# A change to a kernel

A Trainium2 kernel in raw Bass. Each change is traced through the code before it is run; then its result is given, and at the end why.

## The inputs

From the reference program:

~~~python
D_MODEL = 1024
BATCH = 1
SEQ = 256
DEPTH = 2
N_MIXERS = 2
RET_QK_DIM = 256
RET_HEADS = D_MODEL // RET_QK_DIM
RET_V_DIM = 2 * RET_QK_DIM
RET_QK = RET_HEADS * RET_QK_DIM
RET_V = RET_HEADS * RET_V_DIM
RET_CHUNK = 128
ROPE_BASE = 10000.0
DILATED_PAIRS = ((128, 1), (512, 4), (2048, 16))
ATT_GROUPS = 3
ATT_HEAD_DIM = 64
ATT_HEADS = D_MODEL // ATT_HEAD_DIM
ATT_GROUP_W = ATT_HEADS * ATT_HEAD_DIM
BAND_BLOCK = 128
NUM_BUCKETS = 32
MAX_DISTANCE = 2048
D_FF = ((8 * D_MODEL + 3 * 256 - 1) // (3 * 256)) * 256
DEEPNORM_ALPHA = (2 * DEPTH) ** 0.25
DEEPNORM_BETA = (8 * DEPTH) ** -0.25
LN_EPS = 1e-5
GN_EPS = 1e-5
D_MIX = D_MODEL
ATT_HEADS_2 = 8
ATT_HD = 64
D_ATT = ATT_HEADS_2 * ATT_HD
D_CONV = 256
CONV_GROUPS = 4
CONV_K = 31
D_RNN = 256
RNN_BLOCKS = 4
RNN_BD = D_RNN // RNN_BLOCKS
RNN_CONV_K = 4
RG_C = 8.0
Q_BLOCK = 128
EPS = 1e-6
Q0, Q1 = 0, D_ATT
K0, K1 = Q1, Q1 + D_ATT
V0, V1 = K1, K1 + D_ATT
F0, F1 = V1, V1 + ATT_HEADS_2
R0, R1 = C1, C1 + D_RNN
def setup_inputs(seed=0):
    out = dict(first_inputs(seed))
    for name, value in second_inputs(seed + 1).items():
        if name != "x":
            out[name + "_2"] = value
    return out
def setup_inputs(seed=0):
    import zlib
    import numpy as np
    out = dict(_drawn_inputs(seed))
    spreads = {}
    factors = {'rel_bias': 2.99,
     'norm1_g_2': 4.299,
     'conv_dw_b_2': 11.632,
     'conv_ln_g_2': 42.876,
     'conv_ln_b_2': 44.051,
     'rg_conv_b_2': 2.8,
     'rg_b_r_2': 24.07,
     'rg_b_i_2': 8.0,
     'norm2_g_2': 29.693,
     'final_g_2': 35.296}
    for name, (base, spread) in spreads.items():
        noise = np.random.default_rng([zlib.crc32(name.encode()), seed]).standard_normal(out[name].shape)
        drawn = base * np.exp(spread * noise) if base else spread * noise
        out[name] = __import__('jax').numpy.asarray(drawn.astype(out[name].dtype))
    for name, factor in factors.items():
        out[name] = (out[name] * factor).astype(out[name].dtype)
    return out
~~~

## The kernel

This version passes the check below. Parts that the changes do not touch are left out, as marked.

~~~python
from contextlib import ExitStack
import numpy as np
import concourse.bass as bass
from concourse import mybir
F32 = mybir.dt.float32
F32R = mybir.dt.float32r
U32 = mybir.dt.uint32
ACT = mybir.ActivationFunctionType
ALU = mybir.AluOpType
AX = mybir.AxisListType.X
P = 128
T = 256
D = 1024
DB = D // P
TILE = 1024
NC_T = T // P
RH, RQ, RV = 4, 256, 512
RVB = RH * RV // P
FF = 2816
FU = FF // P // 2
# ... lines 21 to 23 left out
ALPHA = 4 ** 0.25
# ... lines 25 to 31 left out
FULL_ROWS, SHORT = 3, 4
# ... lines 33 to 36 left out
RET_V, RET_QK, RET_G, RET_O = 16, 16, 32, 48
FFN_TILES = 6 * FU
ATT_TILES = 80
# ... lines 40 to 42 left out
START = {"ret": 0, "ffn0": 64, "att": 64 + FFN_TILES, "ffn1": 64 + FFN_TILES + ATT_TILES}
# ... lines 44 to 46 left out
EV = {"ret": 0, "ffn0": 32, "att": 32 + 4 * FU, "ffn1": 32 + 4 * FU + 48}
# ... lines 48 to 51 left out
ATT_OUT = [(part, h) for h in range(2) for part in range(3)] + [(3, 0), (3, 1)]
PAIR = {"ret": 0, "ffn0": 8, "ffn1": 8 + FU, "b0": 8 + 2 * FU, "b1": 8 + 2 * FU + 64}
# ... lines 54 to 59 left out
V_CW, V_CB, V_CG, V_CN, V_RW, V_RB, V_BR, V_BI, V_LAM, V_BF, V_EPS1, V_EPS2 = \
    104, 228, 232, 236, 240, 256, 260, 264, 268, 272, 274, 275
NVEC = 276
def build(nc, stream, x_in, consts, ret_c, att_c, vecs, rg_w, keys, scratch, out):
    with ExitStack() as ctx:
        def sb(name, cols, dt=F32):
            return ctx.enter_context(nc.sbuf_tensor(name, [P, *cols], dt))
        def sem(name):
            return ctx.enter_context(nc.semaphore(name))
        arena = sb("arena", [32768])
        xr = sb("xr", [NC_T, D])
# ... lines 71 to 73 left out
        low = sb("wl", [4, DB, P], F32R)
        wl = [low[:, i, :, :] for i in range(4)]
        wh = [sb(f"wh{i}", [DB, P], F32R) for i in range(4)]
        mh, ml = sb("mh", [4, T], F32R), sb("ml", [4, T], F32R)
        cst = sb("cst", [NCONST])
        vec = sb("vec", [NVEC])
# ... lines 80 to 85 left out
        ps = ctx.enter_context(nc.psum_tensor("ps", [P, 8, 512], F32))
        ps_a, ps_t, ps_x = ps[:, 0:4, :], ps[:, 4:6, :], ps[:, 6:8, :]
        acc = ps_a.rearrange("p a (b t) -> p (a b) t", b=2)
# ... lines 89 to 101 left out
        zc, squares = ar(0, NC_T, D), ar(2048, D)
        ln_rows = ar(3072, 2, D)
        by_rstd, nst = ar(5120, NC_T, P), ar(5376, NC_T, 8)
        vec_rows = ar(6144, P)
        acc_rows = ps_a.rearrange("p (c h) n -> p c h n", c=NC_T)
        xr_halves = xr[:, :, :].rearrange("p c (h n) -> p c h n", h=2)
        zT = [ps[:, bank, at:at + T] for bank, at in
# ... lines 109 to 165 left out
        o_rows = ar(8192, NC_T, D)
        raw_ready = [sem(f"raw_ready{i}") for i in range(4)]
        w_hi, w_lo, mm_done, evac = sem("w_hi"), sem("w_lo"), sem("mm_done"), sem("evac")
        m_hi, m_lo = sem("m_hi"), sem("m_lo")
        const_in, vec_in, x_in_s, retc_in, attc_in = sem("const_in"), sem("vectors_in"), sem("x_in"), sem("retc_in"), sem("attc_in")
# ... lines 171 to 178 stand in the diff
        rope_mm, rope_done = sem("rope_mm"), sem("rope_done")
        r_s, r_sd, r_y, r_yg, r_sq, r_var, r_std, r_out = (
            sem(f"ret_{s}") for s in "scores decayed y gated squares var std out".split())
        f_mid = sem("ffn_mid")
        b_vec, b_vecc, b_store = sem("bias_vec"), sem("bias_vec_copied"), sem("bias_stored")
        b_in = [sem(f"bias_in{n}") for n in range(4)]
        a_shared, a_s1 = sem("att_scores_bank_shared"), sem("att_scores1")
        a_s, a_b, a_m1, a_m, a_e, a_p, a_t, a_tc, a_o, a_oc, a_hi, a_lo = (
            sem(f"att_{s}") for s in "scores biased max1 max exp probs turned turned_copied out out_copied hi lo".split())
        z_done, cum_done = sem("forget_z"), sem("forget_cum")
        z_abs, z_ln = sem("forget_abs"), sem("forget_ln")
        cv_y, cv_mean, cv_cen, cv_sq, cv_var, cv_std, cv_n, cv_o = (
            sem(f"conv_{s}") for s in "y mean centred squares var std normed out".split())
        bd_in, xc_done, rg_mm, rg_sig, rg_la, rg_exp, rg_m2, rg_mult, rg_o = (
            sem(s) for s in "bd_in rnn_x rnn_mm rnn_sigmoid rnn_log_a rnn_exp rnn_m2 rnn_mult rnn_out".split())
        sp_abs, sp_exp = sem("rate_abs"), sem("rate_exp")
        mask_in, rows_in = sem("mask_rounded"), sem("head_rows_in")
        cv_hi, cv_lo, rg_hi, rg_lo = sem("conv_hi"), sem("conv_lo"), sem("rnn_hi"), sem("rnn_lo")
        k_in, p_s, p_sc, pick_step, p_exp, p_e, p_t, p_tc = (
            sem(s) for s in "keys_in peer_scores peer_scores_copied peer_pick_step peer_exp "
            "peer_picked peer_turned peer_turned_copied".split())
        g_hot, g_gated = sem("peer_onehots"), sem("peer_gated_rows")
        g_mm, g_mul = sem("peer_gates"), sem("peer_weighted")
        g_put, g_late = sem("peer_gates_put"), sem("peer_late_weighted")
        o_ready, o_stored = sem("out_ready"), sem("out_stored")
        block = ctx.enter_context(nc.Block())
        NORMS = [("ln", "acc", V_LNG, V_LNB), ("ln", "acc", V_LNG + 8, V_LNB + 8),
                 ("ln", "acc", V_LNG + 16, V_LNB + 16), ("ln", "acc", V_LNG + 24, V_LNB + 24),
                 ("rms", None, V_N1, None), ("rms", "acc", V_N2, None),
                 ("rms", "acc", V_N1 + 8, None), ("rms", "acc", V_N2 + 8, None),
                 ("rms", "acc", V_FIN, None)]
# ... lines 210 to 219 stand in the diff
                sp.dma_start(raw[:, slot, :], stream[bass.ds(g, 1), :, :].rearrange("a p n -> p (a n)")) \
                    .then_inc(raw_ready[slot], 16)
            def rows_behind(b):
                n = b - START["att"]
# ... lines 224 to 229 left out
                if h == 0 and g == 0:
                    sp.wait_ge(b_store, 16)
                    sp.wait_ge(n_up, 4)
# ... lines 233 to 274 left out
            for name, end in (("b0", START["b1"]), ("b1", TILES)):
                g = START[name]
                one_by_one(g, [g + j for j in B_FIRST])
                in_parts(g + 7, value_parts(g + B_VALUES, 4))
# ... lines 279 to 284 stand in the diff
            pool.dma_start(vec[:, :], vecs).then_inc(vec_in, 16)
            pool.wait_ge(x_turned, 4)
            pool.dma_start(rc, ret_c).then_inc(retc_in, 16)
            def gains(k):
                pool.dma_start(ln_rows, bass.AP(norm_rows.tensor, 8 * k * P, [[0, P], [32 * P, 2], [1, D]])) \
                    .then_inc(ln_in, 16)
# ... lines 291 to 294 left out
            pool.wait_ge(n_up, 2)
            gains(1)
            pool.wait_ge(n_lo, split_before[1])
# ... lines 298 to 301 left out
            pool.wait_ge(n_up, 4)
            pool.wait_ge(a_b, AH)
            gains(2)
            pool.wait_ge(n_up, 6)
            gains(3)
            for k in range(2):
                pool.wait_ge(n_lo, split_before[5 + 2 * k])
                pool.dma_start(bd, rg_w[k]).then_inc(bd_in, 16)
                pool.wait_ge(n_lo, split_before[6 + 2 * k])
# ... lines 311 to 320 stand in the diff
            steps = [0]
            def link(ins):
                steps[0] = steps[0] + 1
                ins.then_inc(act_step, 1)
                act.wait_ge(act_step, steps[0])
            def hi(b, i=None, body=0):
                if i is None and b >= TILES:
                    return
                n = 0 if i is None else i
                act.wait_ge(raw_ready[b % 4], 16 * (b // 4 + 1) + n * (4 * body))
                if b >= 4:
                    act.wait_ge(mm_done, (b - 3) + n * body)
                A(wh[b % 4][:, :, :], raw[:, b % 4, :].rearrange("p (a b) -> p a b", a=DB), ACT.Copy) \
                    .then_inc(w_hi, 1)
            def evacuate(g, e, dst, func=ACT.Copy, i=None, body=0, ebody=0, scale=1.0, bias=None,
                         src=None, rows=P, back=False):
                n = 0 if i is None else i
                act.wait_ge(mm_done, g + 1 + n * body)
                src = ps_t[0:rows, e % 2, 0:T] if src is None else src
                if back:
                    src = src.rearrange("p (c t) -> p c t", c=NC_T)[:, :, ::-1]
# ... lines 342 to 352 left out
            def values(g0, n0, count, dst):
                for m in range(count):
                    hi(g0 + m + 2)
                    if m % 4 == 3:
                        n = m // 4
                        act.wait_ge(mm_done, g0 + m + 1)
# ... lines 359 to 362 left out
            def pair_hi(src, u, i=None, step=0, tile=0, body=0):
                n = 0 if i is None else i
                if tile:
# ... lines 366 to 388 stand in the diff
                    act.wait_ge(n_turned, split_before[k] + b + 1)
                    if kind == "ln":
                        A(xh[:, b, :], zT[b], ACT.Identity, bias=vec[:, bias + b:bias + b + 1]).then_inc(n_hi, 1)
                    else:
                        A(xh[:, b, :], zT[b], ACT.Copy, scale=vec[:, gain + b:gain + b + 1]).then_inc(n_hi, 1)
# ... lines 394 to 396 left out
            for g in range(4):
                act.wait_ge(x_turned, g + 1)
                A(xh[:, 2 * g:2 * g + 2, :], acc[:, 2 * g:2 * g + 2, :], ACT.Copy).then_inc(x_hi, 1)
# ... lines 400 to 419 left out
            def ret_std(h):
                act.wait_ge(r_var, h + 1)
                A(rstat[:, h % 2, 0, :], ps_x[:, 1, 0:T], ACT.Sqrt, bias=vec[:, V_EPS1:V_EPS1 + 1],
                  scale=1.0 / RV).then_inc(r_std, 1)
# ... lines 424 to 434 left out
            for j in range(12):
                hi(RET_O + j + 2)
                if j % 2:
                    u = j // 2 + 2
                    act.wait_ge(r_out, u // 2 + 1)
# ... lines 440 to 446 stand in the diff
                def a_tiles(g, e, u, i=None):
                    for j in range(4):
                        hi(g + j + 2, i, 12)
                        dst = (fg if j < 2 else fu)[:, u % 2, (j % 2) * T:(j % 2 + 1) * T]
                        evacuate(g + j, e + j, dst, ACT.Silu if j < 2 else ACT.Copy, i=i, body=12)
                def pair(u, tile, i=None):
                    n = 0 if i is None else i
                    act.wait_ge(f_mid, FU * k + u + 1 + n * 2)
# ... lines 455 to 457 left out
                with act.Fori(0, (FU - 1) // 2) as i:
                    A(unused, ones[:, 0:1], ACT.Silu)
                    for v in range(2):
                        b = g0 + 4 + 6 * v
                        a_tiles(b, e0 + 4 + 4 * v, v + 1, i)
                        hi(b + 4 + 2, i, 12)
# ... lines 464 to 470 stand in the diff
                hi(g + 2)
                if i % 2:
# ... lines 473 to 475 left out
            for i in range(6):
                att_tile(0, i)
                if i == 3:
                    act.wait_ge(b_vec, 1)
                    for g in range(G3):
                        A(bv[0:AH, g, :], ps_a[0:AH, g, 0:384], ACT.Copy).then_inc(b_vecc, 1)
            values(g0 + 6, 4, 24, av)
            def exps1(h):
                act.wait_ge(a_m1, h + 1)
                A(probs_at[h % 4][:, 0:768], probs_at[h % 4][:, 0:768], ACT.Exp, bias=ast[:, h % 2, 2:3],
                  accum_out=ast[:, h % 2, 4:5]).then_inc(act_step, 1)
                steps[0] += 1
            def exps0(h):
                act.wait_ge(a_m, h + 1)
                A(probs_at[h % 4][:, 768:1152], probs_at[h % 4][:, 768:1152], ACT.Exp, bias=ast[:, h % 2, 3:4],
                  accum_out=ast[:, h % 2, 5:6]).then_inc(a_e, 1)
            def turned(h):
# ... lines 493 to 535 left out
            hi(g0 + 77)
            turned(14)
            hi(g0 + 78)
            turned(15)
# ... lines 540 to 548 stand in the diff
                dsts = [(fz[0:H2, 0, :], ACT.Identity, {"bias": vec[0:H2, V_BF + k:V_BF + k + 1], "rows": H2})]
                dsts += [(ca[:, j, :], ACT.Copy, {}) for j in range(2)]
# ... lines 551 to 556 left out
                def exps2(h):
# ... lines 558 to 561 left out
                    A(p2[:, s, 0:256], ps[:, s, 0:256], ACT.Exp, bias=st2[:, s, 2:3],
                      accum_out=st2[:, s, 4:5]).then_inc(act_step, 1)
                    A(p2[:, s, 256:384], ps[:, s, 256:384], ACT.Exp, bias=st2[:, s, 3:4],
                      accum_out=st2[:, s, 5:6]).then_inc(a_e, 1)
# ... lines 566 to 575 left out
                for p in range(27):
# ... lines 577 to 587 left out
                    elif p == 5:
                        act.wait_ge(rg_mm, k + 1)
                        for b in range(2):
                            c = 2 * k + b
                            A(rr[:, b, :], ps_a[:, 0, b * T:(b + 1) * T], ACT.Sigmoid,
                              bias=vec[:, V_BR + c:V_BR + c + 1]).then_inc(rg_sig, 1)
                            A(ri[:, b, :], ps_a[:, 1, b * T:(b + 1) * T], ACT.Sigmoid,
                              bias=vec[:, V_BI + c:V_BI + c + 1]).then_inc(rg_sig, 1)
# ... lines 596 to 620 left out
                    elif p == 23:
                        act.wait_ge(cv_cen, k + 1)
                        A(csq, cy, ACT.Square).then_inc(cv_sq, 1)
                    elif p == 24:
                        act.wait_ge(cv_var, k + 1)
                        A(cstd[:, 0, :], ps_t[:, 1, 0:T], ACT.Sqrt, bias=vec[:, V_EPS2:V_EPS2 + 1],
                          scale=1.0 / 256).then_inc(cv_std, 1)
                    elif p == 25:
                        act.wait_ge(cv_n, k + 1)
                        for b in range(2):
                            c = 2 * k + b
                            A(o2[:, 4 + b, :], cy[:, b, :], ACT.Silu, scale=vec[:, V_CG + c:V_CG + c + 1],
# ... lines 633 to 639 stand in the diff
                        act.wait_ge(p_s, 8 * k + 2 * j + c + 1)
                        A(sc[:, 8 * c + 2 * j:8 * c + 2 * j + 2, :, :],
                          ps_a[:, (2 * j + c) % 4, :].rearrange("p (a b c) -> p a b c", a=2, b=2), ACT.Copy) \
# ... lines 643 to 668 left out
                def gate_rows(n):
# ... lines 670 to 672 left out
                    for j in range(4):
                        t = 4 * n + j
                        ins = A(gated[n % 3][:, j, :], oh[n % 2][:, j, :].bitcast(F32), ACT.Copy,
                                scale=gT[:, t:t + 1])
                    ins.then_inc(g_gated, 1)
                def late_hidden(n):
                    g, m, known = gu + U_FREE + n, U_FREE + n, min(4 * n, T)
                    act.wait_ge(mm_done, g + 1)
                    src = ps_t[:, (eu + m) % 2, 0:T]
# ... lines 682 to 695 left out
                gv, u0 = g0 + 173, PAIR[f"b{k}"]
# ... lines 697 to 708 left out
                with act.Fori(0, 31) as i:
                    for j in range(4):
                        hi(gv + j + 2, i, 4)
                        if j % 2:
                            u = j // 2 + 2
# ... lines 714 to 720 stand in the diff
            steps = [0]
            def link(ins, wait=True):
                steps[0] = steps[0] + 1
                ins.then_inc(dve_step, 1)
                if wait:
                    dve.wait_ge(dve_step, steps[0])
            def lo(b, i=None, body=0):
                if i is None and b >= TILES:
                    return
                n = 0 if i is None else i
                dve.wait_ge(w_hi, b + 1 + n * body)
                V.tensor_tensor(wl[b % 4][:, :, :], raw[:, b % 4, :].rearrange("p (a b) -> p a b", a=DB),
                                wh[b % 4][:, :, :].bitcast(F32), ALU.subtract).then_inc(w_lo, 1)
# ... lines 734 to 737 left out
            def pair_lo(src, u, i=None, step=0):
                n = 0 if i is None else i
                dve.wait_ge(m_hi, u + 1 + n * step)
# ... lines 741 to 765 stand in the diff
                    dve.wait_ge(n_mu, 2 * ln_before[k] + c + 1)
                    V.scalar_tensor_tensor(out=zc[:, c, :], in0=xr[:, c, :], scalar=nst[:, c, 1:2],
                                           in1=ln_rows[:, 0, :], op0=ALU.add, op1=ALU.mult).then_inc(n_zc, 1)
                def scaled(c):
                    dve.wait_ge(n_std, 2 * k + c + 1)
                    link(V.reciprocal(nst[:, c, 4:5], nst[:, c, 3:4]))
                    if split:
                        V.tensor_scalar(by_rstd[:, c, :], ident, nst[:, c, 4:5], None, ALU.mult).then_inc(n_by, 1)
# ... lines 774 to 803 stand in the diff
                        V.scalar_tensor_tensor(out=xl[:, b, :], in0=zT[b], scalar=vec[:, bias + b:bias + b + 1],
                                               in1=xh[:, b, :].bitcast(F32), op0=ALU.add, op1=ALU.subtract) \
                            .then_inc(n_lo, 1)
                    else:
# ... lines 808 to 815 stand in the diff
            lo(0)
            lo(1)
            dve.wait_ge(const_in, 16)
            dve.wait_ge(vec_in, 16)
            V.tensor_tensor(head_rows[:, :], ident[:, 0:H2], ident[:, 32:32 + H2], ALU.add).then_inc(rows_in, 1)
# ... lines 821 to 823 left out
            for g in range(4):
                dve.wait_ge(x_hi, g + 1)
                b = slice(2 * g, 2 * g + 2)
                V.tensor_tensor(xl[:, b, :], acc[:, b, :], xh[:, b, :].bitcast(F32), ALU.subtract).then_inc(x_lo, 1)
# ... lines 828 to 924 left out
            for j in range(12):
                lo(RET_O + j + 2)
                if j % 2:
                    u = j // 2 + 2
# ... lines 929 to 935 stand in the diff
                def mid(u, e, i=None):
                    n = 0 if i is None else i
# ... lines 938 to 945 left out
                with dve.Fori(0, (FU - 1) // 2) as i:
                    for v in range(2):
# ... lines 948 to 950 left out
                        mid(v + 1, e0 + 8 + 4 * v, i)
                        lo(b + 4 + 2, i, 12)
# ... lines 953 to 959 stand in the diff
            values(g0 + 6, 4, 24, av)
            def softmax_max(n, s, st, views):
                dve.wait_ge(a_s, n + 1)
                for c, v in enumerate(views):
# ... lines 964 to 993 left out
            def outs_lo(p):
                dve.wait_ge(a_hi, p + 1)
                high, low = (mh, ml) if p < 4 else (xh, xl)
# ... lines 997 to 1021 left out
            att_scale(15)
            lo(g0 + 77)
            outs_lo(6)
# ... lines 1025 to 1033 stand in the diff
                link(V.memset(cpad[:, :, 0:32], 0.0), wait=False)
                link(V.memset(xrp[:, :, 0:4], 0.0), wait=False)
                link(V.memset(decay_r.bitcast(F32), 0.0))
                n0 = AH + H2 * k
                z = [fz[0:H2, j, :] for j in range(6)]
                def short_taps(t):
                    for b in range(2):
                        w = V_RW + (2 * k + b) * RK + t
                        src = xrp[:, b, t + 1:t + 1 + T]
# ... lines 1043 to 1056 left out
                def taps(first, end, blocks=(0, 1)):
                    for t in range(first, end):
                        for b in blocks:
                            w = V_CW + (2 * k + b) * CK + t
                            src = cpad[:, b, t + 2:t + 2 + T]
# ... lines 1062 to 1077 left out
                def heads_lo(j):
                    dve.wait_ge(a_hi, DB + 4 * k + j + 1)
                    high, low = (mh[:, 1 + j, :], ml[:, 1 + j, :]) if j < 3 else (xh[:, 3, :], xl[:, 3, :])
# ... lines 1081 to 1165 left out
                V.scalar_tensor_tensor(out=cy, in0=ps_t[:, 0, 0:T].unsqueeze(1).to_broadcast([P, 2, T]),
                                       scalar=-1.0 / 256, in1=cy, op0=ALU.mult, op1=ALU.add).then_inc(cv_cen, 1)
                lo(g0 + 26)
                dve.wait_ge(cv_std, k + 1)
                link(V.reciprocal(cstd[:, 1, :], cstd[:, 0, :]))
                V.tensor_tensor(cy, cy, cstd[:, 1, :].unsqueeze(1).to_broadcast([P, 2, T]), ALU.mult) \
                    .then_inc(cv_n, 1)
# ... lines 1173 to 1179 stand in the diff
                    lo(g0 + 29 + q + 2)
                    at[0] += 1
                pick = [0]
# ... lines 1183 to 1188 left out
                split = 16 * FULL_ROWS
# ... lines 1190 to 1318 left out
                gv, u0 = g0 + 173, PAIR[f"b{k}"]
# ... lines 1320 to 1329 left out
                with dve.Fori(0, 31) as i:
                    for j in range(4):
                        lo(gv + j + 2, i, 4)
                        if j % 2:
                            u = j // 2 + 2
# ... lines 1335 to 1341 stand in the diff
            def passes(out_ap, parts_l, parts_r, first=True, last=True, skip=False):
                (lh, ll), (rh, rl) = parts_l, parts_r
                M(out_ap, lh, rh, start=first, stop=False, skip_group_check=skip)
                M(out_ap, lh, rl, start=False, stop=False, skip_group_check=skip)
                return M(out_ap, ll, rh, start=False, stop=last, skip_group_check=skip)
            def wait_tile(b, i, body):
                pe.wait_ge(w_lo, b + 1 + (0 if i is None else i * body))
# ... lines 1349 to 1354 stand in the diff
                for c in range(DB):
                    if norm is not None:
# ... lines 1357 to 1362 stand in the diff
                pe.wait_ge(m_lo, u + 1 + (0 if i is None else i * ustep))
                s = 2 * (u % 2) + j
                for c in range(NC_T):
                    t = slice(c * P, (c + 1) * P)
                    for h in range(2):
                        ins = passes(ps_a[:, 2 * c + h, :], (mh[:, s, t], ml[:, s, t]),
                                     (wh[b % 4][:, 4 * h:4 * h + 4, :].rearrange("p a b -> p (a b)"),
# ... lines 1370 to 1390 stand in the diff
                for kb in range(2):
                    high, low = mixed(2 * part + kb)
                    for c in range(NC_T):
                        t = slice(c * P, (c + 1) * P)
                        ins = passes(ps_a[:, 2 * c + h, :], (high[:, t], low[:, t]),
                                     (wh[b % 4][:, kb:DB:2, :], wl[b % 4][:, kb:DB:2, :]),
# ... lines 1397 to 1414 stand in the diff
                        tile(g0 + j, e0 + j, i, 4, 4)
            def values(g0, n0, count):
                for m in range(count):
# ... lines 1418 to 1424 left out
                    for kb in range(2):
                        for c in range(NC_T):
                            d, t = 2 * (m % 4) + kb, slice(c * P, (c + 1) * P)
                            ins = passes(ps_a[:, 2 * (n % 2) + c, :], (xh[:, d, t], xl[:, d, t]),
                                         (wh[b % 4][:, kb:DB:2, :], wl[b % 4][:, kb:DB:2, :]),
                                         d == 0, d == DB - 1, skip=True)
                    ins.then_inc(mm_done, 1)
            def all_values(n):
# ... lines 1433 to 1451 stand in the diff
                for c in range(NC_T):
                    ins = nc.tensor.transpose(acc[:, b, c * P:(c + 1) * P], xr[:, c, b * P:(b + 1) * P], ident)
                if b % 2:
                    ins.then_inc(x_turned, 1)
            pe.wait_ge(vec_in, 16)
            nc.tensor.transpose(ps_x[0:104, 0, 0:P], vec[:, 0:104], ident).then_inc(rows_in_vec, 1)
# ... lines 1458 to 1516 left out
            tile_b(RET_O + 2, 1, 0)
            tile_b(RET_O + 3, 1, 1)
            with pe.Fori(0, 2) as i:
# ... lines 1520 to 1527 stand in the diff
                g0, e0, u0 = START[name], EV[name], PAIR[name]
                for j in range(4):
                    tile_a(g0 + j, e0 + j, norm=2 * k if j == 0 else None)
                for v in range(2):
                    b = g0 + 4 + 6 * v
                    for j in range(4):
# ... lines 1534 to 1547 stand in the diff
            for i in range(6):
                tile_a(g0 + i, e0 + i, norm=1 if i == 0 else None)
# ... lines 1550 to 1621 left out
            def att_out(j):
                part, h = ATT_OUT[j]
# ... lines 1624 to 1657 left out
            for k in range(2):
# ... lines 1659 to 1810 left out
                gv, u0 = g0 + 173, PAIR[f"b{k}"]
                for j in range(4):
                    tile_b(gv + j, u0 + j // 2, j % 2, first=(j == 0))
                with pe.Fori(0, 30) as i:
# ... lines 1815 to 1822 stand in the diff
    c = np.zeros((P, NCONST), np.float32)
    p = np.arange(P)
# ... lines 1825 to 1860 left out
def kernel(**inputs):
# ... lines 1862 to 1867 left out
    at = [0]
# ... lines 1869 to 1934 left out
~~~

## The check

Each version is built for the chip and then run in the instruction-level simulator with its race detector on. The run must end, and the outputs must be finite and agree with the reference within bounds. A version can fail by a data race, a semaphore race, a deadlock, NaN or inf, wrong values, a read of memory that it has not written, or a refusal by the build. The simulator fills memory that was never written with NaN and refuses most reads of bytes that still belong to an earlier tile.

## Change 1, to the kernel above

~~~diff
--- before.py
+++ after.py
@@ -171,8 +171,8 @@
         x_turned, x_hi, x_lo = sem("x_turned"), sem("x_hi"), sem("x_lo")
         v_rows = [sem(f"value_rows{c}") for c in range(NC_T)]
         dve_step, act_step = sem("dve_step"), sem("act_step")
-        n_acc0, n_row, n_mu, n_zc, n_std, n_by, n_turned, n_hi, n_lo, n_up = (
-            sem(f"norm_{s}") for s in "first_chunk residual mean centred std diagonal turned "
+        n_acc0, n_half, n_row, n_mu, n_zc, n_std, n_by, n_turned, n_hi, n_lo, n_up = (
+            sem(f"norm_{s}") for s in "first_chunk second_chunk_half residual mean centred std diagonal turned "
             "hi lo updated".split())
         rows_in_vec, rows_copied, rows_stored, ln_in = (
             sem(f"norm_rows_{s}") for s in "turned copied stored loaded".split())
@@ -210,10 +210,11 @@
         split_before = [8 * sum(j not in (3, 8) for j in range(k)) for k in range(10)]
         ln_before = [sum(m == "ln" for m, *_ in NORMS[:k]) for k in range(10)]
         acc_before = [sum(src == "acc" for _, src, _, _ in NORMS[:k]) for k in range(10)]
-        row_before = [2 * sum(src is not None for _, src, _, _ in NORMS[:k]) for k in range(10)]
+        row_before = [3 * sum(src is not None for _, src, _, _ in NORMS[:k]) for k in range(10)]
         def acc_tiles(k):
             return [START["ffn0"], START["att"], START["ffn1"], START["b0"], 0,
                     START["b0"] + 29, START["b1"], START["b1"] + 29, TILES][k]
+        OUT_PIECES = [(0, 0, D), (1, 0, D // 2), (1, D // 2, D)]
         @block.sync
         def _(sp):
             def load(slot, g):
@@ -279,6 +280,10 @@
                 one_by_one(g + 11, [g + j for j in B_REST])
                 in_parts(g + 21, out_parts(g + 21, B_PARTS))
                 in_order(g + 29, end)
+            for n, (c, a, z) in enumerate(OUT_PIECES):
+                sp.wait_ge(o_ready, n + 1)
+                sp.dma_start(out[c * P:(c + 1) * P, a:z], o_rows[:, c, a:z]).then_inc(o_stored, 16)
+            sp.wait_ge(o_stored, 16 * len(OUT_PIECES))
         @block.gpsimd
         def _(pool):
             pool.dma_start(xr[:, :, :], x_in.rearrange("(c p) d -> p c d", p=P)).then_inc(x_in_s, 16)
@@ -311,10 +316,6 @@
                 pool.dma_start(pk, keys[k]).then_inc(k_in, 16)
             pool.wait_ge(m_lo, PAIR["b1"] + 10)
             pool.dma_start(ln_rows[:, 0, :], bass.AP(norm_rows.tensor, V_FIN * P, [[0, P], [1, D]])).then_inc(ln_in, 16)
-            for c in range(NC_T):
-                pool.wait_ge(o_ready, c + 1)
-                pool.dma_start(out[c * P:(c + 1) * P, :], o_rows[:, c, :]).then_inc(o_stored, 16)
-            pool.wait_ge(o_stored, 32)
         @block.scalar
         def _(act):
             A = nc.scalar.activation
@@ -366,23 +367,34 @@
                     act.wait_ge(mm_done, tile + n * body)
                 s = 2 * (u % 2)
                 A(mh[:, s:s + 2, :], src, ACT.Copy).then_inc(m_hi, 1)
-            def norm(k, nxt=None):
+            def norm(k, nxt=None, before=0, after=0):
                 kind, source, gain, bias = NORMS[k]
-                eps = V_EPS1 if kind == "ln" else V_EPS2
+                eps = vec[:, V_EPS1:V_EPS1 + 1] if kind == "ln" else vec[:, V_EPS2:V_EPS2 + 1]
                 A(unused, ones[:, 0:1], ACT.Sqrt)
+                for n in range(before):
+                    hi(nxt + n)
                 for c in range(NC_T):
                     if kind == "ln":
                         act.wait_ge(n_mu, 2 * ln_before[k] + c + 1)
+                        link(A(squares, xr[:, c, :], ACT.Square, accum_out=nst[:, c, 2:3], bias=nst[:, c, 1:2]))
                     elif source is None:
                         act.wait_ge(n_up, 2 * ln_before[k - 1] + c + 1)
+                        link(A(squares, xr[:, c, :], ACT.Square, accum_out=nst[:, c, 2:3]))
+                    elif c == 0:
+                        act.wait_ge(n_row, row_before[k] + 1)
+                        link(A(squares, xr[:, c, :], ACT.Square, accum_out=nst[:, c, 2:3]))
                     else:
-                        act.wait_ge(n_row, row_before[k] + c + 1)
-                    centre = {"bias": nst[:, c, 1:2]} if kind == "ln" else {}
-                    link(A(squares, xr[:, c, :], ACT.Square, accum_out=nst[:, c, 2:3], **centre))
-                    A(nst[:, c, 3:4], nst[:, c, 2:3], ACT.Sqrt, bias=vec[:, eps:eps + 1], scale=1.0 / D) \
-                        .then_inc(n_std, 1)
-                    if nxt is not None:
-                        hi(nxt + c)
+                        act.wait_ge(n_row, row_before[k] + 2)
+                        link(A(squares[:, 0:512], xr_halves[:, 1, 0, :], ACT.Square, accum_out=nst[:, 1, 5:6]))
+                        link(A(nst[:, 1, 6:7], nst[:, 1, 5:6], ACT.Identity, bias=eps, scale=1.0 / D))
+                        act.wait_ge(n_row, row_before[k] + 3)
+                        link(A(squares[:, 512:D], xr_halves[:, 1, 1, :], ACT.Square, accum_out=nst[:, 1, 2:3]))
+                        eps = nst[:, 1, 6:7]
+                    A(nst[:, c, 3:4], nst[:, c, 2:3], ACT.Sqrt, bias=eps, scale=1.0 / D).then_inc(n_std, 1)
+                    if c == 0 and k == 4:
+                        hi(nxt + 1)
+                for n in range(before, before + after):
+                    hi(nxt + n)
                 if k in (3, 8):
                     return
                 for b in range(DB):
@@ -440,7 +452,7 @@
                     pair_hi(ry[:, 2 * u:2 * u + 2, :], u, tile=RET_O + j + 1)
             for j in range(12, 14):
                 hi(RET_O + j + 2)
-            norm(0, START["ffn0"])
+            norm(0, START["ffn0"], 1, 1)
             def ffn(k):
                 name = f"ffn{k}"
                 g0, e0, u0 = START[name], EV[name], PAIR[name]
@@ -464,7 +476,7 @@
                         pair(v + 1, b, i)
                         hi(b + 5 + 2, i, 12)
             ffn(0)
-            norm(1, START["att"])
+            norm(1, START["att"], 1, 1)
             g0, e0 = START["att"], EV["att"]
             def att_tile(p, i):
                 g, m = g0 + (24 + 6 * p if p else 0) + i, 8 * (i // 2) + p
@@ -540,9 +552,9 @@
             hi(g0 + 79)
             outs(7)
             outs_hi(7)
-            norm(2, START["ffn1"])
+            norm(2, START["ffn1"], 1, 1)
             ffn(1)
-            norm(3)
+            norm(3, START["b0"], 1)
             norm(4, START["b0"])
             for k in range(2):
                 g0, e0 = START[f"b{k}"], EV[f"b{k}"]
@@ -633,7 +645,7 @@
                               bias=vec[:, V_CN + c:V_CN + c + 1]).then_inc(cv_o, 1)
                         act.wait_ge(cv_o, 2 * k + 2)
                         A(xh[:, 4:6, :], o2[:, 4:6, :], ACT.Copy).then_inc(cv_hi, 1)
-                norm(5 + 2 * k, g0 + 29)
+                norm(5 + 2 * k, g0 + 29, 2)
                 gu, eu = g0 + 45, e0 + 33
                 def keys_scored(j):
                     for c in range(NC_T):
@@ -714,7 +726,10 @@
                             pair_hi(hid[:, bass.ds(i * 4 + 2 * u, 2), :], u0 + u, i, 2, gv + j + 1, 4)
                 for j in range(124, 126):
                     hi(gv + j + 2)
-                norm(6 + 2 * k, START["b1"] if k == 0 else None)
+                if k == 0:
+                    norm(6, START["b1"], 1, 1)
+                else:
+                    norm(8)
         @block.vector
         def _(dve):
             V = nc.vector
@@ -741,25 +756,32 @@
                 s = 2 * (u % 2)
                 V.tensor_tensor(ml[:, s:s + 2, :], src, mh[:, s:s + 2, :].bitcast(F32), ALU.subtract) \
                     .then_inc(m_lo, 1)
-            def residual(k, c):
-                ln = NORMS[k][0] == "ln"
-                total = {"accum_out": nst[:, c, 0:1]} if ln else {}
-                return V.scalar_tensor_tensor(out=xr_halves[:, c, :, :], in0=xr_halves[:, c, :, :],
-                                              scalar=ALPHA if ln else 1.0, in1=acc_rows[:, c, :, :],
-                                              op0=ALU.mult, op1=ALU.add, **total)
-            def norm(k, nxt=None):
+            def residual(k, c, halves):
+                ln, h = NORMS[k][0] == "ln", slice(halves[0], halves[-1] + 1)
+                at = 5 if halves == (1,) else 0
+                total = {"accum_out": nst[:, c, at:at + 1]} if ln else {}
+                V.scalar_tensor_tensor(out=xr_halves[:, c, h, :], in0=xr_halves[:, c, h, :],
+                                       scalar=ALPHA if ln else 1.0, in1=acc_rows[:, c, h, :],
+                                       op0=ALU.mult, op1=ALU.add, **total).then_inc(n_row, 1)
+            def norm(k, nxt=None, before=0, after=0, first_sum=None):
                 kind, source, gain, bias = NORMS[k]
                 ln, split = kind == "ln", k not in (3, 8)
-                def chunk_row(c):
-                    if source == "acc":
-                        if c == 0:
-                            dve.wait_ge(n_acc0, acc_before[k] + 1)
-                        else:
-                            dve.wait_ge(mm_done, acc_tiles(k))
-                        residual(k, c).then_inc(n_row, 1)
+                def row0():
+                    dve.wait_ge(n_acc0, acc_before[k] + 1)
+                    residual(k, 0, (0, 1))
                     if ln:
-                        dve.wait_ge(n_row, row_before[k] + c + 1)
-                        V.tensor_scalar(nst[:, c, 1:2], nst[:, c, 0:1], -1.0 / D, None, ALU.mult).then_inc(n_mu, 1)
+                        dve.wait_ge(n_row, row_before[k] + 1)
+                        V.tensor_scalar(nst[:, 0, 1:2], nst[:, 0, 0:1], -1.0 / D, None, ALU.mult).then_inc(n_mu, 1)
+                def row1_half():
+                    dve.wait_ge(n_half, acc_before[k] + 1)
+                    residual(k, 1, (0,))
+                def row1():
+                    dve.wait_ge(mm_done, acc_tiles(k))
+                    residual(k, 1, (1,))
+                    if ln:
+                        dve.wait_ge(n_row, row_before[k] + 3)
+                        V.tensor_scalar(nst[:, 1, 1:2], nst[:, 1, 0:1], nst[:, 1, 5:6], -1.0 / D,
+                                        ALU.add, ALU.mult).then_inc(n_mu, 1)
                 def centred(c):
                     if c == 0:
                         dve.wait_ge(ln_in, 16 * (ln_before[k] + 1))
@@ -774,30 +796,38 @@
                 def updated(c):
                     V.scalar_tensor_tensor(out=xr[:, c, :], in0=zc[:, c, :], scalar=nst[:, c, 4:5],
                                            in1=ln_rows[:, 1, :], op0=ALU.mult, op1=ALU.add).then_inc(n_up, 1)
-                chunk_row(0)
-                if ln:
-                    centred(0)
-                chunk_row(1)
-                scaled(0)
-                if k == 3:
-                    updated(0)
-                elif k == 8:
-                    dve.wait_ge(ln_in, 16 * 5)
-                    V.scalar_tensor_tensor(out=o_rows[:, 0, :], in0=xr[:, 0, :], scalar=nst[:, 0, 4:5],
-                                           in1=ln_rows[:, 0, :], op0=ALU.mult, op1=ALU.mult).then_inc(o_ready, 1)
-                if ln:
-                    centred(1)
-                elif split:
-                    lo(nxt)
-                scaled(1)
-                if k == 3:
-                    updated(1)
-                elif k == 8:
-                    V.scalar_tensor_tensor(out=o_rows[:, 1, :], in0=xr[:, 1, :], scalar=nst[:, 1, 4:5],
-                                           in1=ln_rows[:, 0, :], op0=ALU.mult, op1=ALU.mult).then_inc(o_ready, 1)
+                def out_piece(c, a, z):
+                    V.scalar_tensor_tensor(out=o_rows[:, c, a:z], in0=xr[:, c, a:z], scalar=nst[:, c, 4:5],
+                                           in1=ln_rows[:, 0, a:z], op0=ALU.mult, op1=ALU.mult).then_inc(o_ready, 1)
+                for n in range(before):
+                    lo(nxt + n)
+                if source is None:
+                    scaled(0)
+                    lo(nxt + 1)
+                    scaled(1)
+                else:
+                    row0()
+                    if ln:
+                        centred(0)
+                    row1_half()
+                    if k != 2:
+                        scaled(0)
+                    row1()
+                    if k == 2:
+                        scaled(0)
+                    elif k == 3:
+                        updated(0)
+                    if ln:
+                        centred(1)
+                    scaled(1)
+                    if k == 3:
+                        updated(1)
+                    elif k == 8:
+                        dve.wait_ge(ln_in, 16 * 5)
+                        for piece in OUT_PIECES[1:] + OUT_PIECES[:1]:
+                            out_piece(*piece)
                 if not split:
                     return
-                lo(nxt if ln else nxt + 1)
                 for b in range(DB):
                     dve.wait_ge(n_hi, split_before[k] + b + 1)
                     if ln:
@@ -808,8 +838,9 @@
                         V.scalar_tensor_tensor(out=xl[:, b, :], in0=zT[b], scalar=vec[:, gain + b:gain + b + 1],
                                                in1=xh[:, b, :].bitcast(F32), op0=ALU.mult, op1=ALU.subtract) \
                             .then_inc(n_lo, 1)
+                for n in range(before, before + after):
+                    lo(nxt + n)
                 if ln:
-                    lo(nxt + 1)
                     for c in range(NC_T):
                         lo(nxt + 2 + c)
                         updated(c)
@@ -929,7 +960,7 @@
                     pair_lo(ry[:, 2 * u:2 * u + 2, :], u)
             for j in range(12, 14):
                 lo(RET_O + j + 2)
-            norm(0, START["ffn0"])
+            norm(0, START["ffn0"], 1, 1)
             def ffn(k):
                 name = f"ffn{k}"
                 g0, e0, u0 = START[name], EV[name], PAIR[name]
@@ -953,7 +984,7 @@
                         rest(v + 1, i)
                         lo(b + 5 + 2, i, 12)
             ffn(0)
-            norm(1, START["att"])
+            norm(1, START["att"], 1, 1)
             g0, e0 = START["att"], EV["att"]
             for i in range(2, 6):
                 lo(g0 + i + 2)
@@ -1025,9 +1056,9 @@
             lo(g0 + 78)
             lo(g0 + 79)
             outs_lo(7)
-            norm(2, START["ffn1"])
+            norm(2, START["ffn1"], 1, 1)
             ffn(1)
-            norm(3)
+            norm(3, START["b0"], 1)
             norm(4, START["b0"])
             for k in range(2):
                 g0, e0 = START[f"b{k}"], EV[f"b{k}"]
@@ -1173,7 +1204,7 @@
                 lo(g0 + 27)
                 mixed_lo(cv_hi, cv_lo, 4)
                 lo(g0 + 28)
-                norm(5 + 2 * k, g0 + 29)
+                norm(5 + 2 * k, g0 + 29, 2)
                 gu = g0 + 45
                 at = [0]
                 for q in range(6):
@@ -1335,7 +1366,10 @@
                             pair_lo(hid[:, bass.ds(i * 4 + 2 * u, 2), :], u0 + u, i, 2)
                 for j in range(124, 126):
                     lo(gv + j + 2)
-                norm(6 + 2 * k, START["b1"] if k == 0 else None)
+                if k == 0:
+                    norm(6, START["b1"], 1, 1)
+                else:
+                    norm(8)
         @block.tensor
         def _(pe):
             M = nc.tensor.matmul
@@ -1349,6 +1383,12 @@
             def wait_free(e, i, ebody):
                 if e >= 2:
                     pe.wait_ge(evac, e - 1 + (0 if i is None else i * ebody))
+            def turn(k, c, b):
+                src = zc if NORMS[k][0] == "ln" else xr
+                ins = M(zT[b][:, c * P:(c + 1) * P], src[:, c, b * P:(b + 1) * P], by_rstd[:, c, :],
+                        start=True, stop=True)
+                if c == 1:
+                    ins.then_inc(n_turned, 1)
             def tile_a(b, e, i=None, body=0, ebody=0, norm=None):
                 wait_tile(b, i, body)
                 wait_free(e, i, ebody)
@@ -1357,6 +1397,8 @@
                         pe.wait_ge(n_lo, split_before[norm] + c + 1)
                     ins = passes(ps_t[:, e % 2, 0:T], (wh[b % 4][:, c, :], wl[b % 4][:, c, :]),
                                  (xh[:, c, :], xl[:, c, :]), c == 0, c == DB - 1)
+                    if norm is not None and c < 2:
+                        turn(norm, 1, 6 + c)
                 ins.then_inc(mm_done, 1)
             def tile_b(b, u, j, first=False, last=False, i=None, body=0, ustep=0):
                 wait_tile(b, i, body)
@@ -1370,21 +1412,26 @@
                                       wl[b % 4][:, 4 * h:4 * h + 4, :].rearrange("p a b -> p (a b)")),
                                      first, last, skip=True)
                 ins.then_inc(mm_done, 1)
-            def last_pair(b, u):
-                wait_tile(b, None, 0)
-                pe.wait_ge(m_lo, u + 1)
-                for j, c, h in ((0, 0, 0), (0, 0, 1), (0, 1, 0), (1, 0, 0), (1, 0, 1), (0, 1, 1), (1, 1, 0), (1, 1, 1)):
+            def last_tiles(b, slots):
+                def block(n, c, h):
+                    u, j = slots[n]
                     t = slice(c * P, (c + 1) * P)
-                    s, w = 2 * (u % 2) + j, (b + j) % 4
-                    if (j, c, h) == (1, 0, 0):
-                        wait_tile(b + 1, None, 0)
-                    ins = passes(ps_a[:, 2 * c + h, :], (mh[:, s, t], ml[:, s, t]),
-                                 (wh[w][:, 4 * h:4 * h + 4, :].rearrange("p a b -> p (a b)"),
-                                  wl[w][:, 4 * h:4 * h + 4, :].rearrange("p a b -> p (a b)")),
-                                 False, j == 1, skip=True)
-                    if (j, c, h) == (1, 0, 1):
-                        ins.then_inc(n_acc0, 1)
-                ins.then_inc(mm_done, 2)
+                    s, w = 2 * (u % 2) + j, (b + n) % 4
+                    return passes(ps_a[:, 2 * c + h, :], (mh[:, s, t], ml[:, s, t]),
+                                  (wh[w][:, 4 * h:4 * h + 4, :].rearrange("p a b -> p (a b)"),
+                                   wl[w][:, 4 * h:4 * h + 4, :].rearrange("p a b -> p (a b)")),
+                                  False, n == len(slots) - 1, skip=True)
+                for n, (u, j) in enumerate(slots):
+                    wait_tile(b + n, None, 0)
+                    pe.wait_ge(m_lo, u + 1)
+                    block(n, 0, 0)
+                    ins = block(n, 0, 1)
+                ins.then_inc(n_acc0, 1)
+                for n in range(len(slots)):
+                    ins = block(n, 1, 0)
+                ins.then_inc(n_half, 1)
+                for n in range(len(slots)):
+                    block(n, 1, 1).then_inc(mm_done, 1)
             def out_part(b, first, h, part, mixed, wait_part):
                 wait_tile(b, None, 0)
                 wait_part(part)
@@ -1397,18 +1444,20 @@
                                      first and kb == 0, False, skip=True)
                 ins.then_inc(mm_done, 1)
             def last_parts(b, part, mixed, wait_part):
+                def block(c, h):
+                    t, w = slice(c * P, (c + 1) * P), (b + h) % 4
+                    for kb in range(2):
+                        high, low = mixed(2 * part + kb)
+                        ins = passes(ps_a[:, 2 * c + h, :], (high[:, t], low[:, t]),
+                                     (wh[w][:, kb:DB:2, :], wl[w][:, kb:DB:2, :]), False, kb == 1, skip=True)
+                    return ins
                 wait_tile(b, None, 0)
                 wait_part(part)
-                for h, c, kb in ((0, 0, 0), (0, 0, 1), (0, 1, 0), (1, 0, 0), (1, 0, 1), (0, 1, 1), (1, 1, 0), (1, 1, 1)):
-                    high, low = mixed(2 * part + kb)
-                    t, w = slice(c * P, (c + 1) * P), (b + h) % 4
-                    if (h, c, kb) == (1, 0, 0):
-                        wait_tile(b + 1, None, 0)
-                    ins = passes(ps_a[:, 2 * c + h, :], (high[:, t], low[:, t]),
-                                 (wh[w][:, kb:DB:2, :], wl[w][:, kb:DB:2, :]), False, kb == 1, skip=True)
-                    if (h, c, kb) == (1, 0, 1):
-                        ins.then_inc(n_acc0, 1)
-                ins.then_inc(mm_done, 2)
+                block(0, 0)
+                wait_tile(b + 1, None, 0)
+                block(0, 1).then_inc(n_acc0, 1)
+                block(1, 0).then_inc(n_half, 1)
+                block(1, 1).then_inc(mm_done, 2)
             def run(tile, g0, e0, count):
                 with pe.Fori(0, count // 4) as i:
                     for j in range(4):
@@ -1433,19 +1482,15 @@
                 for c in range(NC_T):
                     pe.wait_ge(v_rows[c], n)
             def norm(k):
-                kind = NORMS[k][0]
-                src = zc if kind == "ln" else xr
+                kind, source = NORMS[k][0], NORMS[k][1]
                 for c in range(NC_T):
                     pe.wait_ge(n_by, split_before[k] // 4 + c + 1)
                     if kind == "ln":
                         pe.wait_ge(n_zc, 2 * ln_before[k] + c + 1)
-                    for b in range(DB):
-                        if c == 1 and b >= 6:
-                            pe.wait_ge(n_lo, split_before[k] + b - 5)
-                        ins = M(zT[b][:, c * P:(c + 1) * P], src[:, c, b * P:(b + 1) * P], by_rstd[:, c, :],
-                                start=True, stop=True)
-                        if c == 1:
-                            ins.then_inc(n_turned, 1)
+                    for b in (0, 1, 4, 5, 6, 7, 2, 3) if c == 0 else range(6):
+                        if (c, b) == (0, 2) and source is not None:
+                            pe.wait_ge(n_row, row_before[k] + 3)
+                        turn(k, c, b)
             pe.wait_ge(const_in, 16)
             pe.wait_ge(x_in_s, 16)
             for b in range(DB):
@@ -1520,8 +1565,7 @@
                 for j in range(4):
                     tile_b(RET_O + 4 + j, 2 + j // 2, j % 2, i=i, body=4, ustep=2)
             tile_b(RET_O + 12, 6, 0)
-            tile_b(RET_O + 13, 6, 1)
-            last_pair(RET_O + 14, 7)
+            last_tiles(RET_O + 13, [(6, 1), (7, 0), (7, 1)])
             norm(0)
             def ffn(k):
                 name = f"ffn{k}"
@@ -1534,14 +1578,21 @@
                         tile_a(b + j, e0 + 4 + 4 * v + j)
                     for j in range(2):
                         tile_b(b + 4 + j, u0 + v, j, first=(v == 0 and j == 0))
-                with pe.Fori(0, (FU - 1) // 2 - 1) as i:
+                with pe.Fori(0, (FU - 1) // 2 - 2) as i:
                     for v in range(2):
                         b = g0 + 16 + 6 * v
                         for j in range(4):
                             tile_a(b + j, e0 + 12 + 4 * v + j, i, 12, 8)
                         for j in range(2):
                             tile_b(b + 4 + j, u0 + 2 + v, j, i=i, body=12, ustep=2)
-                last_pair(g0 + FFN_TILES - 2, u0 + FU - 1)
+                for v in range(2):
+                    u = FU - 3 + v
+                    b, e = g0 + 6 * u + 4, e0 + 4 * u + 4
+                    for j in range(4):
+                        tile_a(b + j, e + j)
+                    for j in range(2 - v):
+                        tile_b(b + 4 + j, u0 + u, j)
+                last_tiles(g0 + FFN_TILES - 3, [(u0 + FU - 2, 1), (u0 + FU - 1, 0), (u0 + FU - 1, 1)])
             ffn(0)
             norm(1)
             g0, e0 = START["att"], EV["att"]
@@ -1815,8 +1866,7 @@
                     for j in range(4):
                         tile_b(gv + 4 + j, u0 + 2 + j // 2, j % 2, i=i, body=4, ustep=2)
                 tile_b(gv + 124, u0 + 62, 0)
-                tile_b(gv + 125, u0 + 62, 1)
-                last_pair(gv + 126, u0 + 63)
+                last_tiles(gv + 125, [(u0 + 62, 1), (u0 + 63, 0), (u0 + 63, 1)])
                 if k == 0:
                     norm(6)
 def constants():
~~~

### Trace

1. The hunks, in order.
- Semaphores: `n_half` is new, with name "second_chunk_half".
- `row_before` goes from 2 to 3 per norm with a source. `OUT_PIECES` is new.
- Sync now stores `o_rows` to `out` in three pieces. The two-piece pool stores go.
- ACT `norm`: `before`/`after` prefetches, half-row squares, `nst` columns 5 and 6, and new call arguments.
- DVE `residual`/`norm`: chunk 1 is taken in halves, `scaled(0)` moves, the `lo` calls move, and `out_piece` writes `o_rows`.
- PE: `turn`; `tile_a` issues turns 6 and 7; `last_tiles` replaces `last_pair`; `last_parts` is reordered; `norm` has a new block order.
- PE ffn: the Fori is one trip shorter, with a hand-unrolled tail. The ret and values tails use three final tiles.

2. Counts of `n_row`. `residual` increments it once per call: `row0`, `row1_half`, `row1`. That is 3 per norm whose source is not None, matching `row_before`. In an LN norm, `nst[:, 1, 1:2]` is made after `dve.wait_ge(n_row, row_before[k] + 3)`, from `nst[:, 1, 0:1]` (half 0) and `nst[:, 1, 5:6]` (half 1, since `at = 5 if halves == (1,)`). (s0 + s5)·(-1/D) is the negated mean. This closes.

3. RMS statistics on ACT. For chunk 1 the wait at +2 covers half 0. Its sum goes to column 5, and `Identity` with scale 1/D and bias eps goes to column 6. The wait at +3 covers half 1, whose sum goes to column 2. Sqrt(col2/D + col6) is the wanted value. Each intermediate passes through `link`. `nst` has 8 columns, so 5 and 6 are inside it. `eps` is rebound only in the last trip, c = 1.

4. Ffn tile numbering. FU = 2816/128/2 = 11. The prologue covers tiles 0..15. The Fori has (10//2) - 2 = 3 trips and covers 16..51, units 2..7. The tail has u = 8 with b = 52..57 and e = e0+36, equal to e0+12+8·3. Then u = 9 has b = 58..61 and tile 62 (`range(2 - v)`). `last_tiles(g0 + 63, ...)` takes 63, 64 and 65. FFN_TILES is 66, so every tile is met once. For ret, 12 is followed by 13..15; for values, 124 by 125..127.

5. Can holding back three `mm_done` increments deadlock? In ffn, `hi(g0+65)` needs `mm_done` g0+62, reached by tile 61. `hi(nxt)` with nxt = g0+66 needs g0+63, reached by tile 62, before `last_tiles`. `hi(nxt+1)` needs g0+64, which comes from `block(0, 1, 1)`, and ACT asks for it only after the statistics. The pair for unit 10 waits for `mm_done` g0+58, before the tail. Values: `pair_hi` for u = 63 waits for gv+124, after tile 123. With `before=2` at g0+29, `hi(g0+30)` needs g0+27, given by tile g0+26 ahead of a two-tile `last_parts`. No cycle shows.

6. PSUM banks in the tails. `last_tiles` finishes banks 0 and 1, increments `n_acc0`, finishes bank 2 for every tile, increments `n_half`, then writes bank 3. DVE reads banks 0 and 1 after `n_acc0`, bank 2 after `n_half`, and bank 3 after `mm_done`. The Trainium skill's PSUM page makes a shared bank and quadrant at one time a collision; none is shared here. `last_parts` gives the same order 0, 1, 2, 3.

7. Early transposes. `n_by` for chunk 0 can now come before `row1` reads bank 3. PE writes blocks 0, 1, 4, 5, 6, 7 and then waits for `n_row` +3 before block 2. The bank list of `zT` is left out, so which blocks lie in bank 3 cannot be read; the order suits blocks 2 and 3 there. Blocks 6 and 7 of chunk 1 now follow the `n_lo` +1 and +2 waits in `tile_a`, the same waits as the old `split_before[k] + b - 5`. `n_turned` totals 6 + 2 = 8. The first tile of norms 0, 1 and 2 passes `norm=`; the block-b calls are left out.

8. Moved `hi`/`lo`. For k = 4, norm 3 handles nxt (`norm(3, START["b0"], 1)` on both engines) and norm 4 handles nxt+1 (`if c == 0 and k == 4`, and `lo(nxt + 1)`). Norms 0, 1, 2 and 6 do one before and one after on both engines; 5 and 7 do two before. Each weight tile is rounded once.

9. Output stores. Who writes the bytes that sync reads, and is the count matched to the piece? `OUT_PIECES = [(0, 0, D), (1, 0, D // 2), (1, D // 2, D)]`. Sync runs `for n, (c, a, z) in enumerate(OUT_PIECES)` with `sp.wait_ge(o_ready, n + 1)`:
- n = 0: `o_ready` ≥ 1, reads `o_rows[:, 0, 0:1024]`.
- n = 1: `o_ready` ≥ 2, reads `o_rows[:, 1, 0:512]`.
- n = 2: `o_ready` ≥ 3, reads `o_rows[:, 1, 512:1024]`.

DVE runs `for piece in OUT_PIECES[1:] + OUT_PIECES[:1]`:
- `o_ready` 1: `o_rows[:, 1, 0:512]` written.
- `o_ready` 2: `o_rows[:, 1, 512:1024]` written.
- `o_ready` 3: `o_rows[:, 0, 0:1024]` written.

The two orders differ. Sync's first store is released when only half of row chunk 1 exists, while chunk 0 is written two DVE instructions later.

10. Does another wait order them? Before the loop sync only issues weight loads, all of tiles that precede the last norm. Its one wait in the first trip is `o_ready` ≥ 1. DVE never waits for `o_stored`. So the DMA read of `o_rows[:, 0, :]` and the DVE write of the same bytes have no order. The other two stores are safe: their pieces are complete at counts 1 and 2, and sync waits for 2 and 3.

11. Which symptom comes first? `o_rows` is `ar(8192, NC_T, D)`, part of the shared arena, so stale contents may be finite and rows 0..127 of `out` would also be wrong. The race detector sees the unordered DMA read and DVE write during the run, before any output comparison. A refusal for a read of memory not written would need unwritten arena there, and the printed lines do not show that.

12. Weighing: steps 2 to 8 show no fault in the printed lines, with the `zT` banks and block-b first tiles unseen. The order mismatch in step 9 holds on every schedule. The forecast is a data race on `o_rows` chunk 0 between the sync queue's store and the last VectorE output piece; wrong values would follow if the race went unreported.

Verdict before the run: it fails with a data race (chance of passing: 3 in 100).

### Result

The version failed with a data race.

~~~text
RaceCondition: Single-core race (core 0)
READ(arena) without proper synchronization with prior op WRITE(arena) which is DVE instruction #2888, but this READ is only synchronized with DVE instructions through #2886. The current op is SDMA packets on HWDGE queue of SP (qSPDynamicHW) engines 0,1,2,3,4,5,6,7,8,9,10,11,12,13,14,15 (#926 on engine 0).
Prior Instruction I-9861 : DVE TensorScalarPtr out=[dt.float32@arena_set+8192:[[32768, 128], [1, 1024]]] in=[dt.float32@xr_set:[[2048, 128], [1, 1024]], dt.float32@arena_set+5380:[[32768, 128], [1, 1]], dt.float32@arena_set+3072:[[32768, 128], [1, 1024]]] op0=AluOpType.mult reverse0=False op1=AluOpType.mult reverse1=False apply_transpose=False is_tensor_scalar_addr=False is_scalar_tensor_tensor=True is_tensor_tensor_scan=False negate_second_output=False  update:S[out_ready]++1
Current Instruction I-680 :  SP DMACopy wait:S[out_ready]>=1 out=[dt.float32@out_dram_set:[[1024, 128], [1, 1024]]] in=[dt.float32@arena_set+8192:[[32768, 128], [1, 1024]]] queue=qSPDynamicHW mode=Copy oob_is_err=True cce_op=AluOpType.bypass single_packet=False ant_dge_precooked=True  update:S[out_stored]+=16
~~~

## Trying a fix

Step 9 found this. The SP store waits `S[out_ready]>=1`, which covers DVE through #2886, the first piece; the bytes at arena+8192, `o_rows` chunk 0, come from #2888, the third. DVE must follow the `OUT_PIECES` order that sync counts by.

~~~diff
--- before.py
+++ after.py
@@ -825,5 +825,5 @@
                     elif k == 8:
                         dve.wait_ge(ln_in, 16 * 5)
-                        for piece in OUT_PIECES[1:] + OUT_PIECES[:1]:
+                        for piece in OUT_PIECES:
                             out_piece(*piece)
                 if not split:
~~~

DVE now writes chunk 0, then the two halves of chunk 1, so counts 1, 2 and 3 of `o_ready` stand for exactly the pieces that sync reads at those counts. No increment or wait is added, and `scaled(0)` and `scaled(1)` both precede the loop. The race stopped the run at the stores, so the output comparison has not been reached; wrong values from the new statistics or the left-out `zT` banks remain the small risk. Chance of passing: 94 in 100.

The patched version passed the check.

The pass confirms the cause: with VectorE following `OUT_PIECES`, each count of `o_ready` releases the store of its own bytes. The patched version was not run on a chip. The patch cures the fault and adds no wait. The three-piece store stays, though chunk 0 is still written only after `row1()` and `scaled(1)`. VectorE need not follow `OUT_PIECES`, as the try puts it: sync could take the pieces in VectorE's order, or its first store could wait for count 3. Reordering the list alone would not serve, because `OUT_PIECES[1:] + OUT_PIECES[:1]` would rotate the new list as well. These alternatives were not run. The other hunks passed together, none tested alone.

## Why change 1 failed

The rule comes from the message: a read must be synchronized with the write of its bytes. When one engine makes the increments in order, a wait covers a piece only if its count is at least the piece's place in that order. Before the change both sides took chunk 0, then chunk 1.

On a chip. The skill's overview says that engines run in parallel and synchronize only through semaphores, so the store could send stale arena bytes to rows 0 to 127 (not run).

The trace in hindsight. The forecast was right. Step 9 decided it by listing both orders against the counts; step 10 showed that no other wait orders the pair, and the message confirms it.

Step 1 leaves the prefix off the new semaphore's name: `sem(f"norm_{s}")` makes it `norm_second_chunk_half`. Nothing rests on that.

Step 10 says too much with "sync only issues weight loads": the sync block's `rows_behind` also waits for `b_store` and for `n_up` at 4. Neither wait orders the first store behind the last output piece, so the conclusion stands.

Step 5 is loose where it puts `mm_done` g0+58 "before the tail": that count comes from tile 57, which step 4 places in the hand-unrolled tail. It still comes before `last_tiles`, which is what the argument needs.

Step 7 rested on the left-out `zT` banks and block-b tiles, and said so. The patched version keeps those lines and passes, which settles that doubt for the simulator, as it does for the deadlock doubt of step 5.

To carry over. When a change splits a result into pieces released by one counting semaphore, write out the producer's order and the consumer's waits piece by piece, and check that each wait's count is at least the place, in the producer's order, of the last piece that the consumer then reads.
